# A change to a kernel

A Trainium2 kernel in raw Bass. Each change is traced through the code before it is run; then its result is given, and at the end why.

## The inputs

From the reference program:

~~~python
D_MODEL = 1024
BATCH = 1
SEQ = 2048
DEPTH = 1
ATTN_HEADS = 16
ATTN_KV_HEADS = 4
HEAD_DIM = 64
ATTN_WIDTH = ATTN_HEADS * HEAD_DIM
KV_WIDTH = ATTN_KV_HEADS * HEAD_DIM
WINDOW = 128
BLOCK = 128
REL_BUCKETS = 32
REL_MAX_DIST = 128
SSM_EXPAND = 2
SSM_WIDTH = SSM_EXPAND * D_MODEL
SSM_HEAD_DIM = 64
SSM_HEADS = SSM_WIDTH // SSM_HEAD_DIM
SSM_GROUPS = 4
SSM_HEADS_PER_GROUP = SSM_HEADS // SSM_GROUPS
SSM_STATE = 128
CONV_WIDTH = 4
CHUNK = 128
XBC_WIDTH = SSM_WIDTH + 2 * SSM_GROUPS * SSM_STATE
DT_MIN = 0.001
DT_MAX = 0.1
N_BRANCH = 2
IN_WIDTH = ATTN_WIDTH + 2 * KV_WIDTH + ATTN_WIDTH + SSM_WIDTH + XBC_WIDTH + SSM_HEADS + N_BRANCH * D_MODEL
EPS = 1e-6
kernel_name = "hybrid_swa_sink_ssd_gated_merge"
_drawn_inputs = setup_inputs
def setup_inputs(seed: int = 0) -> dict:
    key = jax.random.key(seed)
    ks = jax.random.split(key, 20)
    nrm = jax.random.normal
    L, D = DEPTH, D_MODEL
    dt0 = jnp.exp(jax.random.uniform(ks[12], (L, SSM_HEADS)) * (math.log(DT_MAX) - math.log(DT_MIN)) + math.log(DT_MIN))
    return {
        "x": nrm(ks[0], (BATCH, SEQ, D), jnp.float32),
        "c": nrm(ks[1], (BATCH, D), jnp.float32),
        "w_ada": nrm(ks[2], (L, D, 3 * D)) * (0.5 * D ** -0.5),
        "b_ada": 0.01 * nrm(ks[3], (L, 3 * D)),
        "norm_w": 1 + 0.02 * nrm(ks[4], (L, D)),
        "w_in": nrm(ks[5], (L, D, IN_WIDTH)) * D ** -0.5,
        "q_norm_w": 1 + 0.02 * nrm(ks[6], (L, HEAD_DIM)),
        "k_norm_w": 1 + 0.02 * nrm(ks[7], (L, HEAD_DIM)),
        "rel_bias": 0.5 * nrm(ks[8], (REL_BUCKETS, ATTN_HEADS)),
        "sinks": 0.5 * nrm(ks[9], (L, ATTN_HEADS)),
        "conv_w": nrm(ks[10], (L, CONV_WIDTH, XBC_WIDTH)) * CONV_WIDTH ** -0.5,
        "conv_b": 0.01 * nrm(ks[11], (L, XBC_WIDTH)),
        "dt_bias": dt0 + jnp.log(-jnp.expm1(-dt0)),
        "a_log": jnp.log(jax.random.uniform(ks[13], (L, SSM_HEADS), minval=1.0, maxval=16.0)),
        "d_skip": 1 + 0.1 * nrm(ks[14], (L, SSM_HEADS)),
        "ssm_norm_w": 1 + 0.02 * nrm(ks[15], (L, SSM_WIDTH)),
        "w_attn_proj": nrm(ks[16], (L, ATTN_WIDTH, D)) * ATTN_WIDTH ** -0.5,
        "w_ssm_proj": nrm(ks[17], (L, SSM_WIDTH, D)) * SSM_WIDTH ** -0.5,
        "w_out": nrm(ks[18], (L, D, D)) * D ** -0.5,
    }
def setup_inputs(seed=0):
    import zlib
    import numpy as np
    out = dict(_drawn_inputs(seed))
    spreads = {}
    factors = {'b_ada': 8.0,
     'norm_w': 8.0,
     'q_norm_w': 8.0,
     'k_norm_w': 8.0,
     'rel_bias': 7.942,
     'sinks': 200.0,
     'conv_b': 64.0,
     'd_skip': 200.0,
     'ssm_norm_w': 200.0}
    for name, (base, spread) in spreads.items():
        noise = np.random.default_rng([zlib.crc32(name.encode()), seed]).standard_normal(out[name].shape)
        drawn = base * np.exp(spread * noise) if base else spread * noise
        out[name] = __import__('jax').numpy.asarray(drawn.astype(out[name].dtype))
    for name, factor in factors.items():
        out[name] = (out[name] * factor).astype(out[name].dtype)
    return out
~~~

## The kernel

This version passes the check below. Parts that the changes do not touch are left out, as marked.

~~~python
import math
from contextlib import ExitStack
import numpy as np
import concourse.bass as bass
from concourse import mybir
F32, F32R, U32 = mybir.dt.float32, mybir.dt.float32r, mybir.dt.uint32
ALU, ACT, AX = mybir.AluOpType, mybir.ActivationFunctionType, mybir.AxisListType.X
P = 128
D = 1024
S = 2048
KT = D // P
H, KV, HD = 16, 4, 64
GRP = H // KV
SW, SH, SG, SN = 2048, 32, 4, 128
R = SH // SG
CW = 4
NBLK = S // P
# ... lines 18 to 20 left out
MM = 512
# ... lines 22 to 32 left out
NTILES = sum(k[2] for k in KINDS)
# ... lines 34 to 41 left out
def exists(n):
    return not isinstance(n, int) or n >= 0
# ... lines 44 to 50 left out
    return bass.AP(tensor=t.tensor, offset=offset, ap=ap)
def build(nc, a, out):
    scratch = {n: nc.dram_tensor("scr_" + n, (c * P, S), F32, kind="Internal").ap()
               for _, _, c, n in KINDS}
    scratch["attn"] = nc.dram_tensor("scr_attn", (D, S), F32, kind="Internal").ap()
    scratch["y"] = nc.dram_tensor("scr_y", (SW, S), F32, kind="Internal").ap()
    scratch["m"] = nc.dram_tensor("scr_m", (D, S), F32, kind="Internal").ap()
    scratch["rs"] = nc.dram_tensor("scr_rs", (SW // P, S), F32, kind="Internal").ap()
    scratch["rowcum"] = nc.dram_tensor("scr_rowcum", (NBLK * SH, P), F32, kind="Internal").ap()
    scratch["bias"] = nc.dram_tensor("scr_bias", (H, 2 * P), F32, kind="Internal").ap()
    with ExitStack() as ctx:
        def sb(n, s, d=F32):
            return ctx.enter_context(nc.sbuf_tensor(n, s, d))
        k = dict(
            ident=sb("ident", [P, P]), ones=sb("ones", [P, P]), headones=sb("headones", [P, P]),
            triu=sb("triu", [P, P]), tril=sb("tril", [P, P]), neg=sb("neg", [P, P]),
            negcur=sb("negcur", [P, P]),
            bias=sb("bias", [P, H, P]), sink=sb("sink", [P, H]),
# ... lines 69 to 71 left out
            dtb=sb("dtb", [SH, 1]), aneg=sb("aneg", [P, SH]), eps=sb("eps", [P, 1]),
        )
        setup(nc, a, scratch, k)
        with ExitStack() as hctx:
            h = [hctx.enter_context(nc.sbuf_tensor(n, [P, KT, S], F32R)) for n in ("h_hi", "h_lo")]
            normalise(nc, a, k, h)
# ... lines 78 to 84 stand in the diff
class Stage:
    def __init__(self, nc, name):
        self.nc, self.name, self.ctx = nc, name, ExitStack()
# ... lines 88 to 91 left out
    def sb(self, n, s, d=F32):
        return self.ctx.enter_context(self.nc.sbuf_tensor(f"{self.name}_{n}", s, d))
    def ps(self, n, s):
        return self.ctx.enter_context(self.nc.psum_tensor(f"{self.name}_psum_{n}", s, F32))
    def sem(self, n):
        return self.ctx.enter_context(self.nc.semaphore(f"{self.name}_{n}"))
    def block(self):
        return self.ctx.enter_context(self.nc.Block())
def setup(nc, a, scratch, k):
    with Stage(nc, "setup") as st:
# ... lines 102 to 110 left out
        small, onesem, wsem = st.sem("small_loaded"), st.sem("bias_in_loaded"), [st.sem("wada0_loaded"), st.sem("wada1_loaded")]
        consts = st.sem("consts_made")
        ctanh, silu, accd, modp, brp, brs, bst, bld, fin, al_e, chd, modd = [st.sem(n) for n in (
            "c_tanh", "c_silu", "ada_accumulated", "mod_product", "bias_rows_product", "bias_rows_copied",
            "bias_rows_stored", "skew_loaded", "columns_made", "a_exponential", "c_halved", "mod_made")]
        flipped, bias_made = st.sem("bias_flipped"), st.sem("bias_made")
# ... lines 117 to 228 left out
            nc.vector.tensor_scalar(k["gate"][:, :], mod[:, 2 * KT:3 * KT], 0.5, None, ALU.mult).then_inc(fin, 1)
# ... lines 230 to 236 left out
        x_loaded = [st.sem("x0_loaded"), st.sem("x1_loaded")]
# ... lines 238 to 249 left out
            def norm(t, b, j):
                act.wait_ge(x_loaded[b], 16 * j + 16)
                if exists(t - 2):
                    act.wait_ge(transposed, t - 1)
                nc.scalar.activation(xn[:, b, :], x[:, b, :], ACT.Square, accum_out=ss[:, b:b + 1]).then_inc(squares, 1)
                act.wait_ge(squares, t + 1)
                nc.scalar.activation(root[:, b:b + 1], ss[:, b:b + 1], ACT.Sqrt, bias=k["eps"][:, :], scale=1.0 / D).then_inc(rooted, 1)
                act.wait_ge(rstd_made, t + 1)
                nc.scalar.activation(xn[:, b, :], x[:, b, :], ACT.Copy, scale=rstd[:, b:b + 1]).then_inc(x_normed, 1)
                act.wait_ge(h_made, t + 1)
                nc.scalar.activation(h_hi[:, :, bass.ds(t * P, P)],
                                     h32[:, b, :].rearrange("p (k t) -> p k t", k=KT), ACT.Copy).then_inc(hi_made, 1)
# ... lines 262 to 269 left out
                    last = nc.tensor.transpose(tp[:, b, kk * P:(kk + 1) * P], xn[:, b, kk * P:(kk + 1) * P], k["ident"][:, :])
# ... lines 271 to 298 left out
        hi_made, lo_made, multiplied, squared, summed, res_begun, tapped, u_made, inverted, res_made, padded = [
            st.sem(n) for n in ("hi_made", "lo_made", "multiplied", "squared", "summed", "res_begun",
                                "tapped", "u_made", "inverted", "res_made", "padded")]
# ... lines 302 to 314 left out
        before = {}
# ... lines 316 to 416 left out
def decays(nc, scratch, k, dec):
    NCH = NBLK * SH
    TERMS = 8
    with Stage(nc, "decay") as st:
# ... lines 421 to 423 left out
        loaded, biased, turned, cumulated, v1, a1, stored, done = [st.sem(n) for n in (
# ... lines 425 to 427 left out
        def _(sp):
            sp.dma_start(dtt[:, :], scratch["dt"][0:SH, :]).then_inc(loaded, 16)
            sp.wait_ge(done, 1)
            sp.dma_start(scratch["rowcum"].rearrange("(m p) l -> p m l", p=P), rows[:, :, :]).then_inc(stored, 16)
            sp.wait_ge(stored, 16)
        @blk.tensor
        def _(pe):
            pe.wait_ge(biased, 1)
            for c in range(NBLK):
                last = nc.tensor.transpose(pt[:, c * SH:(c + 1) * SH], dtt[:, c * P:(c + 1) * P], k["ident"][0:SH, 0:SH])
            last.then_inc(turned, 1)
            pe.wait_ge(cumulated, 1)
            nc.tensor.matmul(pc[:, :], k["triu"][:, :], dta[:, :], start=True, stop=True)
            nc.tensor.matmul(pe_[:, :], k["ones"][:, :], dta[:, :], start=True, stop=True)
            for m in range(4):
                last = nc.tensor.matmul(pr[:, m, :], dta[:, m * P:(m + 1) * P], k["triu"][:, :], start=True, stop=True)
            last.then_inc(turned, 1)
        @blk.scalar
        def _(act):
            act.wait_ge(v1, 2)
            nc.scalar.activation(u[:, :], u[:, :], ACT.Exp, scale=-1.0).then_inc(a1, 1)
            act.wait_ge(turned, 2)
            nc.scalar.activation(dec["chunk"][:, :], pe_[:, :], ACT.Exp).then_inc(a1, 1)
            act.wait_ge(v1, 3 + 4 + TERMS + 3)
            nc.scalar.activation(dec["toend"][:, :], w[:, :], ACT.Exp).then_inc(a1, 1)
            act.wait_ge(a1, 3)
        @blk.vector
        def _(dve):
            dve.wait_ge(loaded, 16)
            nc.vector.tensor_scalar(dtt[:, :], dtt[:, :], k["dtb"][:, :], None, ALU.add).then_inc(biased, 1)
            dve.wait_ge(turned, 1)
            step = [0]
            def chain(ins):
                step[0] += 1
                ins.then_inc(v1, 1)
                dve.wait_ge(v1, step[0])
# ... lines 464 to 473 left out
            chain(nc.vector.scalar_tensor_tensor(w[:, :], w[:, :], 1.0, u[:, :], ALU.add, ALU.mult))
            chain(nc.vector.tensor_scalar(x[:, :], x[:, :], 0.0, None, ALU.max))
            chain(nc.vector.scalar_tensor_tensor(dec["dt"][:, :], w[:, :], 2.0, x[:, :], ALU.mult, ALU.add))
            assert step[0] == 3 + 4 + TERMS + 2
            nc.vector.tensor_tensor(dta[:, :].rearrange("p (c h) -> p c h", h=SH),
                                    dec["dt"][:, :].rearrange("p (c h) -> p c h", h=SH),
# ... lines 480 to 489 stand in the diff
    XT = R * HD // P
    PAIRS = GRP // 2
    UNITS = 2 * G
    TURNS = NBLK // 2
    with Stage(nc, "mix") as st:
        q = st.sb("q", [P, 2, PAIRS, P]); za = st.sb("za", [P, 2, PAIRS, P]); vt = st.sb("vt", [HD, 2, P])
        bias_cur = st.sb("bias_cur", [P, H, P]); bias_prev = st.sb("bias_prev", [P, H, P])
        keys = [st.sb(f"keys{g}", [P, 2, P]) for g in range(G)]
        vals = [[st.sb(f"vals{g}_{s}", [P, HD]) for s in range(2)] for g in range(G)]
        sc = st.sb("sc", [P, 2, GRP, P]); sp_ = st.sb("sp", [P, GRP, P]); probs = st.sb("probs", [P, GRP, P])
        pcur = st.sb("pcur", [P, GRP, P]); pprev = st.sb("pprev", [P, GRP, P]); carrier = st.sb("carrier", [P, 1])
        mx = st.sb("mx", [P, 2, GRP]); nmx = st.sb("nmx", [P, 2, GRP]); es = st.sb("es", [P, 2, GRP])
# ... lines 502 to 508 stand in the diff
        y = st.sb("y", [P, 2, XT, P]); ysq = st.sb("ysq", [P, XT, P]); ysum = st.sb("ysum", [P, P])
        logs = st.sb("logs", [P, NBLK * G]); rs = st.sb("rs", [P, NBLK * G]); rs_rows = st.sb("rs_rows", [NBLK * G, P])
        p_xt = st.ps("xt", [P, XT, P]); p_cb = st.ps("cb", [P, 4, P]); p_y = st.ps("y", [P, XT, P]); p_st = st.ps("st", [P, R, HD])
        a_loaded = [st.sem(f"attention_in{b}_loaded") for b in range(2)]
        s_loaded = [st.sem(f"scan_in{b}_loaded") for b in range(2)]
        o_stored = [st.sem(f"o{b}_stored") for b in range(2)]
# ... lines 515 to 537 stand in the diff
            with eng.Fori(1, TURNS - 1) as i:
                for m in range(UNITS):
                    step(i, m, UNITS)
            for m in range(UNITS):
                step(TURNS - 1, m, UNITS - 1 - m)
        def heads(t):
            return t.rearrange("q (half pair) k -> q half pair k", half=2)
        def loads(b, i, m):
            return i * (UNITS // 2) + (m // 2 + 1)
        @blk.sync
        def _(sp):
            def load_first(i, m):
                g, b, s = m % G, m % 2, m // G
                t = bass.ds((i * 2 + s) * P, P)
                src = scratch["rowcum"][bass.ds((i * 2 + s) * SH + g * R, R), :].rearrange("(o h) l -> o h l", o=1)
                sp.dma_start(row[:, b, :, :], src.to_broadcast([P, R, P])).then_inc(s_loaded[b], 16)
                sp.dma_start(bt[:, b, :], scratch["xbc"][SW + g * SN:SW + (g + 1) * SN, t]).then_inc(s_loaded[b], 16)
                sp.dma_start(ct[:, b, :], scratch["xbc"][SW + (SG + g) * SN:SW + (SG + g + 1) * SN, t]).then_inc(s_loaded[b], 16)
                sp.dma_start(q[:, b, :, :], scratch["q"][g * GRP * HD:(g + 1) * GRP * HD, t].rearrange("(c p) t -> p c t", p=P)).then_inc(a_loaded[b], 16)
# ... lines 557 to 567 stand in the diff
                             .rearrange("(c p) t -> p c t", p=P)).then_inc(za_loaded[b], 16)
            def step(i, m, left):
# ... lines 570 to 592 stand in the diff
            for s in range(2):
                for g in range(G):
                    r0 = (s * G + g) * TURNS
                    sp.dma_start(to[s, g], rs_rows[r0:r0 + TURNS, None, :].to_broadcast([TURNS, XT, P])).then_inc(rs_stored, 16)
            sp.wait_ge(rs_stored, 16 * 2 * G)
            for b in range(2):
                sp.wait_ge(o_stored[b], 16 * NBLK * G // 2)
                sp.wait_ge(y_stored[b], 16 * NBLK * G // 2)
        @blk.tensor
# ... lines 602 to 609 stand in the diff
                        pe.wait_ge(prev_biased, n - G)
                    else:
                        pe.wait_ge(cur_biased, n)
                both = exists(n - G)
                for h in range(GRP):
                    half, pair = h % 2, h // 2
                    r = slice(HD * half, HD * half + HD)
                    if both:
                        last = nc.tensor.matmul(score[:, half, pair, :, :], q[r, b, pair, :], keys[g][r, :, :], start=True, stop=True)
# ... lines 619 to 625 stand in the diff
                if exists(n - 1):
                    pe.wait_ge(p_copied, n)
# ... lines 628 to 637 stand in the diff
                if both:
                    pe.wait_ge(prev_made, n + 1 - G)
                for half in range(2):
                    to = p_av[HD * half:HD * half + HD, 0:PAIRS, :]
                    hs = slice(PAIRS * half, PAIRS * half + PAIRS)
                    last = nc.tensor.matmul(to, vals[g][s][:, :], pcur[:, hs, :], start=True, stop=not both)
# ... lines 644 to 680 stand in the diff
                if more:
# ... lines 682 to 698 stand in the diff
        def _(act):
# ... lines 700 to 717 stand in the diff
                    last = nc.scalar.activation(sc[:, b, h, :], sc[:, b, h, :], ACT.Exp, bias=nmx[:, b, h:h + 1], accum_out=den[:, b, h:h + 1])
# ... lines 719 to 739 stand in the diff
            act.wait_ge(logged, 1)
            nc.scalar.activation(rs[:, :], logs[:, :], ACT.Exp, scale=-0.5).then_inc(rstd_made, 1)
            act.wait_ge(rs_turned, 1)
            nc.scalar.activation(rs_rows[:, :], p_cb[0:NBLK * G, 0, :], ACT.Copy).then_inc(rs_copied, 1)
        @blk.gpsimd
        def _(pool):
            def end_inputs(i, m):
                n, g, b, s = i * UNITS + m, m % G, m % 2, m // G
                pool.wait_ge(ready, 1)
                pool.wait_ge(xdt_made, n + 1)
                if exists(n - 2):
                    pool.wait_ge(states_made, n - 1)
# ... lines 752 to 764 stand in the diff
                    pool.wait_ge(weighed, n)
                if m == 0:
                    nc.gpsimd.tensor_tensor(carrier[:, :], k["ones"][:, 0:1], k["ones"][:, 0:1], ALU.add)
                if exists(n - G):
                    nc.gpsimd.affine_select(out=pprev[:, :, :], in_=probs[:, :, :], compare_op=ALU.is_gt, fill=0.0, base=0,
# ... lines 770 to 793 stand in the diff
                    dve.wait_ge(cur_biased, n + 1)
                    dve.wait_ge(prev_biased, n + 1 - G)
                    nc.vector.tensor_tensor(sc[:, b, :, :], sc[:, b, :, :], sp_[:, :, :], ALU.max).then_inc(chosen, 1)
                    dve.wait_ge(chosen, n + 1 - G)
                dve.wait_ge(cur_biased, n + 1)
                nc.vector.tensor_reduce(mx[:, b, :], sc[:, b, :, :], AX, ALU.max).then_inc(maxed, 1)
                dve.wait_ge(maxed, n + 1)
                mxv, nmv, esv = (t[:, b, :].rearrange("q (half pair) -> q half pair", half=2) for t in (mx, nmx, es))
                sink = k["sink"][:, hs].rearrange("q (pair half) -> q half pair", half=2)
                nc.vector.tensor_tensor(mxv, mxv, sink, ALU.max).then_inc(sink_maxed, 1)
# ... lines 804 to 881 stand in the diff
def merge(nc, a, scratch, k, out):
    HALF = S // 2
# ... lines 884 to 889 left out
    with Stage(nc, "merge") as st:
        a_raw = st.sb("a_raw", [P, 2, HALF]); rs_row = st.sb("rs_row", [P, 2, HALF])
        rs_loaded = [st.sem(f"rs{b}_loaded") for b in range(2)]
# ... lines 893 to 901 left out
        w_loaded = [st.sem(f"w{b}_loaded") for b in range(2)]
        a_loaded = [st.sem(f"a{b}_loaded") for b in range(2)]
        side_loaded = [st.sem(f"side{b}_loaded") for b in range(2)]
        prev_loaded = [st.sem(f"prev{b}_loaded") for b in range(2)]
        stored = [st.sem(f"res{b}_stored") for b in range(2)]
        a_normed, w_hi_made, w_lo_made, a_hi_made, a_lo_made, multiplied, gated, out_gated, turned, res_made = [st.sem(n) for n in (
# ... lines 908 to 926 left out
        def _(sp):
            def chunk(c, b, h, p, j):
# ... lines 929 to 998 left out
                        last = nc.tensor.transpose(tok[:, b, t, :], prev[:, b, t * P:(t + 1) * P], k["ident"][:, :])
# ... lines 1000 to 1012 left out
            def step(n, b, h, p, j):
                if not (isinstance(n, int) and n == LAST):
                    if exists(n - 1):
                        act.wait_ge(multiplied, n)
                    high_w(1 - b, h + b)
                if p + 1 < len(PASSES):
                    high_a(n + KT, b, h + KT // 2, p + 1, j)
                if PASSES[p][1] == "out":
                    act.wait_ge(multiplied, n + 1)
                    nc.scalar.activation(prev[:, b, :], acc[:, b, :], ACT.Copy, scale=k["gate"][:, bass.ds(j, 1)]).then_inc(out_gated, 1)
# ... lines 1023 to 1047 left out
            def step(n, b, h, p, j):
                what = PASSES[p][1]
                if not (isinstance(n, int) and n == LAST):
                    low_w(n + 1, 1 - b)
                if p + 1 < len(PASSES):
                    norm_a(n + KT, b, h + KT // 2, p + 1, j)
                    low_a(n + KT, b, h + KT // 2, p + 1, j)
                dve.wait_ge(side_loaded[b], 16 * h + 16)
                if exists(n - 2):
                    dve.wait_ge(stored[b], 16 * h)
                if what == "out":
                    dve.wait_ge(turned, n - (OUT0 - 1))
                    nc.vector.tensor_tensor(res[:, b, :], tok[:, b, :, :].rearrange("p t c -> p (t c)"), side[:, b, :], ALU.add).then_inc(res_made, 1)
                    return
                dve.wait_ge(multiplied, n + 1)
                if what == "attn":
                    nc.vector.tensor_tensor(res[:, b, :], acc[:, b, :], side[:, b, :], ALU.mult).then_inc(res_made, 1)
                    return
                nc.vector.tensor_tensor(res[:, b, :], acc[:, b, :], side[:, b, :], ALU.mult).then_inc(gated, 1)
                seen = NJ * (1 + PASSES[p][0])
                dve.wait_ge(gated, n - (seen - 1))
                dve.wait_ge(prev_loaded[b], 16 * (h - (seen // 2 - 1)))
                nc.vector.tensor_tensor(res[:, b, :], res[:, b, :], prev[:, b, :], ALU.add).then_inc(res_made, 1)
# ... lines 1071 to 1078 left out
def columns(v, copies=1):
# ... lines 1080 to 1110 left out
~~~

## The check

Each version is built for the chip and then run in the instruction-level simulator with its race detector on. The run must end, and the outputs must be finite and agree with the reference within bounds. A version can fail by a data race, a semaphore race, a deadlock, NaN or inf, wrong values, a read of memory that it has not written, or a refusal by the build. The simulator fills memory that was never written with NaN and refuses most reads of bytes that still belong to an earlier tile.

## Change 1, to the kernel above

~~~diff
--- before.py
+++ after.py
@@ -78,7 +78,7 @@
             project(nc, a, scratch, k, h)
         with ExitStack() as dctx:
             dec = {n: dctx.enter_context(nc.sbuf_tensor("dec_" + n, [P, NBLK * SH], F32))
-                   for n in ("dt", "cum", "toend", "chunk")}
+                   for n in ("dt", "ncum", "toend", "chunk")}
             decays(nc, scratch, k, dec)
             mixers(nc, scratch, k, dec)
         merge(nc, a, scratch, k, out)
@@ -480,10 +480,10 @@
                                     k["aneg"][:, None, :].to_broadcast([P, NBLK, SH]), ALU.mult).then_inc(cumulated, 1)
             dve.wait_ge(turned, 2)
             nc.vector.tensor_copy(rows[:, :, :], pr[:, :, :]).then_inc(done, 1)
-            nc.vector.tensor_copy(dec["cum"][:, :], pc[:, :]).then_inc(done, 1)
+            nc.vector.tensor_scalar(dec["ncum"][:, :], pc[:, :], -1.0, None, ALU.mult).then_inc(done, 1)
             dve.wait_ge(done, 2)
             dve.wait_ge(a1, 2)
-            chain(nc.vector.tensor_tensor(w[:, :], pe_[:, :], dec["cum"][:, :], ALU.subtract))
+            chain(nc.vector.tensor_tensor(w[:, :], pe_[:, :], dec["ncum"][:, :], ALU.add))
 def mixers(nc, scratch, k, dec):
     assert KV == SG
     G = SG
@@ -502,7 +502,7 @@
         den = st.sb("den", [P, 2, GRP]); rden = st.sb("rden", [P, 2, GRP]); o = st.sb("o", [P, 2, PAIRS, P])
         score = st.ps("score", [P, 2, PAIRS, 2, P])
         p_pt = st.ps("pt", [P, GRP, P]); p_av = st.ps("av", [P, 4, P])
-        bt = st.sb("bt", [P, 2, P]); ct = st.sb("ct", [P, 2, P]); xt = st.sb("xt", [P, 2, XT, P]); zt = st.sb("zt", [P, 2, XT, P])
+        bt = st.sb("bt", [P, 2, P]); ct = st.sb("ct", [P, 2, P]); xt = st.sb("xt", [P, 4, XT, P]); zt = st.sb("zt", [P, 2, XT, P])
         row = st.sb("row", [P, 2, R, P]); seg = st.sb("seg", [P, 2, R, P]); cx = st.sb("cx", [P, 2, R, P])
         cbm = st.sb("cbm", [P, 2, P]); btok = st.sb("btok", [P, 2, P]); xdt = st.sb("xdt", [P, 2, R, HD]); xend = st.sb("xend", [P, 2, R, HD])
         state = [st.sb(f"state{g}", [P, R, HD]) for g in range(G)]
@@ -515,23 +515,25 @@
         y_stored = [st.sem(f"y{b}_stored") for b in range(2)]
         za_loaded = [st.sem(f"attention_gate{b}_loaded") for b in range(2)]
         x_loaded = [st.sem(f"scan_values{b}_loaded") for b in range(2)]
+        zm_loaded = [st.sem(f"scan_gate{b}_loaded") for b in range(2)]
         rs_stored = st.sem("rs_stored")
-        A_LOADS, S_LOADS, X_LOADS = 4 * 16, 3 * 16, 2 * 16
+        A_LOADS, S_LOADS = 4 * 16, 3 * 16
         ready, scored, v_turned, v_made, cur_biased, prev_biased, chosen, maxed, sink_maxed, negated, sink_shifted, exp_made, sink_exp, \
             denominated, inverted, normalised, p_turned, p_copied, cur_made, prev_made, weighed, gated = [st.sem(n) for n in (
                 "ready", "scored", "v_turned", "v_made", "cur_biased", "prev_biased", "chosen", "maxed", "sink_maxed", "negated",
                 "sink_shifted", "exp_made", "sink_exp", "denominated", "inverted", "normalised", "p_turned", "p_copied", "cur_made",
                 "prev_made", "weighed", "gated")]
-        cb_made, x_turned, b_turned, b_copied, seg_made, masked, xdt_made, xend_made, row_exp, seg_exp, c_scaled, m_made, y_made, \
+        cb_made, x_turned, b_turned, b_copied, masked, xdt_made, xend_made, row_exp, seg_exp, c_scaled, m_made, y_made, \
             states_made, decayed, state_new, skipped, z_gated, squared, halved, y_added, y_summed, logged, rstd_made, rs_turned, rs_copied = [st.sem(n) for n in (
-                "cb_made", "x_turned", "b_turned", "b_copied", "seg_made", "masked", "xdt_made", "xend_made", "row_exp", "seg_exp",
+                "cb_made", "x_turned", "b_turned", "b_copied", "masked", "xdt_made", "xend_made", "row_exp", "seg_exp",
                 "c_scaled", "m_made", "y_made", "states_made", "decayed", "state_new", "skipped", "z_gated", "squared", "halved",
                 "y_added", "y_summed", "logged", "rstd_made", "rs_turned", "rs_copied")]
         blk = st.block()
         p_sums = p_cb[:, 2, 0:NBLK * G].rearrange("p (s g i) -> p s g i", s=2, g=G)
         b_psum = p_st[:, 0:P // HD, :].rearrange("p r d -> p (r d)")
+        v_psum = p_st[:, P // HD, :]
         def ahead(i, m, by):
-            return (i, m + by) if m + by < UNITS else (i + 1, m + by - UNITS)
+            return i + (m + by) // UNITS, (m + by) % UNITS
         def steps(eng, step):
             for m in range(UNITS):
                 step(0, m, UNITS)
@@ -557,11 +559,11 @@
                 sp.dma_start(keys[g][0:HD, s, :], scratch["k"][g * HD:(g + 1) * HD, t]).then_inc(a_loaded[b], 16)
                 sp.dma_start(keys[g][HD:P, s, :], scratch["k"][g * HD:(g + 1) * HD, t]).then_inc(a_loaded[b], 16)
                 sp.dma_start(vt[:, b, :], scratch["v"][g * HD:(g + 1) * HD, t]).then_inc(a_loaded[b], 16)
-            def load_values(i, m):
+                sp.dma_start(xt[:, m % 4, :, :], scratch["xbc"][g * R * HD:(g + 1) * R * HD, t].rearrange("(c p) t -> p c t", p=P)).then_inc(x_loaded[b], 16)
+            def load_scan_gate(i, m):
                 g, b, s = m % G, m % 2, m // G
-                t, xr = bass.ds((i * 2 + s) * P, P), slice(g * R * HD, (g + 1) * R * HD)
-                sp.dma_start(xt[:, b, :, :], scratch["xbc"][xr, t].rearrange("(c p) t -> p c t", p=P)).then_inc(x_loaded[b], 16)
-                sp.dma_start(zt[:, b, :, :], scratch["zm"][xr, t].rearrange("(c p) t -> p c t", p=P)).then_inc(x_loaded[b], 16)
+                sp.dma_start(zt[:, b, :, :], scratch["zm"][g * R * HD:(g + 1) * R * HD, bass.ds((i * 2 + s) * P, P)]
+                             .rearrange("(c p) t -> p c t", p=P)).then_inc(zm_loaded[b], 16)
             def load_gate(i, m):
                 g, b, s = m % G, m % 2, m // G
                 sp.dma_start(za[:, b, :, :], scratch["za"][g * GRP * HD:(g + 1) * GRP * HD, bass.ds((i * 2 + s) * P, P)]
@@ -570,23 +572,23 @@
                 n, g, b, s = i * UNITS + m, m % G, m % 2, m // G
                 t = bass.ds((i * 2 + s) * P, P)
                 if left >= 2:
-                    sp.wait_ge(b_turned, n + 1)
-                    sp.wait_ge(seg_made, n + 1)
+                    sp.wait_ge(v_turned, n + 1)
+                    sp.wait_ge(seg_exp, n + 1)
                     sp.wait_ge(c_scaled, n + 1)
                     load_first(*ahead(i, m, 2))
                 sp.wait_ge(ready, 1)
-                sp.wait_ge(z_gated, n + 1)
-                sp.dma_start(scratch["y"][g * R * HD:(g + 1) * R * HD, t].rearrange("(c p) t -> p c t", p=P), y[:, b, :, :]).then_inc(y_stored[b], 16)
-                if left >= 2:
-                    load_values(*ahead(i, m, 2))
                 sp.wait_ge(gated, n + 1)
                 sp.dma_start(scratch["attn"][g * GRP * HD:(g + 1) * GRP * HD, t].rearrange("(c p) t -> p c t", p=P), o[:, b, :, :]).then_inc(o_stored[b], 16)
                 if left >= 2:
                     load_gate(*ahead(i, m, 2))
+                sp.wait_ge(z_gated, n + 1)
+                sp.dma_start(scratch["y"][g * R * HD:(g + 1) * R * HD, t].rearrange("(c p) t -> p c t", p=P), y[:, b, :, :]).then_inc(y_stored[b], 16)
+                if left >= 2:
+                    load_scan_gate(*ahead(i, m, 2))
             for m in range(2):
                 load_first(0, m)
-                load_values(0, m)
                 load_gate(0, m)
+                load_scan_gate(0, m)
             steps(sp, step)
             sp.wait_ge(rs_copied, 1)
             to = scratch["rs"].rearrange("(g c) (i s t) -> s g i c t", c=XT, s=2, t=P)
@@ -602,8 +604,6 @@
         def _(pe):
             def scores(i, m):
                 n, g, b, s = i * UNITS + m, m % G, m % 2, m // G
-                if exists(n - 2):
-                    pe.wait_ge(gated, n - 1)
                 pe.wait_ge(a_loaded[b], A_LOADS * loads(b, i, m))
                 if exists(n - 1):
                     if exists(n - 1 - G):
@@ -619,7 +619,25 @@
                     else:
                         last = nc.tensor.matmul(score[:, half, pair, s, :], q[r, b, pair, :], keys[g][r, s, :], start=True, stop=True)
                 last.then_inc(scored, 1)
-                nc.tensor.transpose(p_av[:, 2, 0:HD], vt[:, b, :], k["ident"][0:HD, 0:HD]).then_inc(v_turned, 1)
+            def prepare(i, m):
+                n, b = i * UNITS + m, m % 2
+                pe.wait_ge(s_loaded[b], S_LOADS * loads(b, i, m))
+                if exists(n - 1):
+                    pe.wait_ge(masked, n)
+                nc.tensor.matmul(p_cb[:, 0, :], bt[:, b, :], ct[:, b, :], start=True, stop=True).then_inc(cb_made, 1)
+                if exists(n - 1):
+                    pe.wait_ge(xdt_made, n)
+                pe.wait_ge(x_loaded[b], 16 * loads(b, i, m))
+                for c in range(XT):
+                    last = nc.tensor.transpose(p_xt[:, c, :], xt[:, m % 4, c, :], k["ident"][:, :])
+                last.then_inc(x_turned, 1)
+                if exists(n - 2):
+                    pe.wait_ge(state_new, n + (G - 1))
+                elif exists(n - 1):
+                    pe.wait_ge(b_copied, n)
+                    pe.wait_ge(v_made, n)
+                nc.tensor.transpose(b_psum, bt[:, b, :], k["ident"][:, :]).then_inc(b_turned, 1)
+                nc.tensor.transpose(v_psum, vt[:, b, :], k["ident"][0:HD, 0:HD]).then_inc(v_turned, 1)
             def turn_p(i, m):
                 n, b = i * UNITS + m, m % 2
                 pe.wait_ge(normalised, n + 1)
@@ -628,10 +646,26 @@
                 for h in range(GRP):
                     last = nc.tensor.transpose(p_pt[:, h, :], sc[:, b, h, :], k["ident"][:, :])
                 last.then_inc(p_turned, 1)
-            def weigh(i, m, more):
+            def outputs(i, m, more):
+                n, g, b = i * UNITS + m, m % G, m % 2
+                pe.wait_ge(xdt_made, n + 1)
+                pe.wait_ge(m_made, n + 1)
+                pe.wait_ge(c_scaled, n + 1)
+                pe.wait_ge(state_new, n + 1)
+                if exists(n - 1):
+                    pe.wait_ge(skipped, n)
+                for r in range(R):
+                    to = p_y[HD * (r % 2):HD * (r % 2) + HD, r // 2, :]
+                    nc.tensor.matmul(to, xdt[:, b, r, :], seg[:, b, r, :], start=True, stop=False)
+                    last = nc.tensor.matmul(to, state[g][:, r, :], cx[:, b, r, :], start=False, stop=True)
+                last.then_inc(y_made, 1)
+                pe.wait_ge(b_copied, n + (2 if more else 1))
+                pe.wait_ge(v_made, n + (2 if more else 1))
+                pe.wait_ge(xend_made, n + 1)
+                nc.tensor.matmul(p_st[:, :, :], btok[:, b, :], xend[:, b, :, :], start=True, stop=True).then_inc(states_made, 1)
+            def weigh(i, m):
                 n, g, s = i * UNITS + m, m % G, m // G
                 both = exists(n - G)
-                pe.wait_ge(v_made, n + (2 if more else 1))
                 if exists(n - 1):
                     pe.wait_ge(gated, n)
                 pe.wait_ge(cur_made, n + 1)
@@ -644,37 +678,6 @@
                     if both:
                         last = nc.tensor.matmul(to, vals[g][1 - s][:, :], pprev[:, hs, :], start=False, stop=True)
                 last.then_inc(weighed, 1)
-            def prepare(i, m):
-                n, b = i * UNITS + m, m % 2
-                pe.wait_ge(s_loaded[b], S_LOADS * loads(b, i, m))
-                if exists(n - 1):
-                    pe.wait_ge(masked, n)
-                nc.tensor.matmul(p_cb[:, 0, :], bt[:, b, :], ct[:, b, :], start=True, stop=True).then_inc(cb_made, 1)
-                if exists(n - 1):
-                    pe.wait_ge(xdt_made, n)
-                pe.wait_ge(x_loaded[b], X_LOADS * loads(b, i, m))
-                for c in range(XT):
-                    last = nc.tensor.transpose(p_xt[:, c, :], xt[:, b, c, :], k["ident"][:, :])
-                last.then_inc(x_turned, 1)
-                if exists(n - 1):
-                    pe.wait_ge(state_new, n + G)
-                nc.tensor.transpose(b_psum, bt[:, b, :], k["ident"][:, :]).then_inc(b_turned, 1)
-            def outputs(i, m):
-                n, g, b = i * UNITS + m, m % G, m % 2
-                pe.wait_ge(xdt_made, n + 1)
-                pe.wait_ge(m_made, n + 1)
-                pe.wait_ge(c_scaled, n + 1)
-                pe.wait_ge(state_new, n + 1)
-                if exists(n - 1):
-                    pe.wait_ge(skipped, n)
-                for r in range(R):
-                    to = p_y[HD * (r % 2):HD * (r % 2) + HD, r // 2, :]
-                    nc.tensor.matmul(to, xdt[:, b, r, :], seg[:, b, r, :], start=True, stop=False)
-                    last = nc.tensor.matmul(to, state[g][:, r, :], cx[:, b, r, :], start=False, stop=True)
-                last.then_inc(y_made, 1)
-                pe.wait_ge(b_copied, n + 1)
-                pe.wait_ge(xend_made, n + 1)
-                nc.tensor.matmul(p_st[:, :, :], btok[:, b, :], xend[:, b, :, :], start=True, stop=True).then_inc(states_made, 1)
             def norm(i, m, more):
                 n = i * UNITS + m
                 pe.wait_ge(y_added, n + 1)
@@ -682,17 +685,20 @@
                     pe.wait_ge(masked, n + 2)
                 nc.tensor.matmul(p_sums[:, m // G, m % G, bass.ds(i, 1)], ysum[:, :], k["ones"][:, 0:1], start=True, stop=True).then_inc(y_summed, 1)
             def step(i, m, left):
-                outputs(i, m)
                 turn_p(i, m)
-                if left:
-                    scores(*ahead(i, m, 1))
-                    prepare(*ahead(i, m, 1))
-                weigh(i, m, left)
-                norm(i, m, left)
+                outputs(i, m, left)
+                weigh(i, m)
+                if exists(i * UNITS + m - 1):
+                    norm(*ahead(i, m, -1), left)
+                if left >= 2:
+                    scores(*ahead(i, m, 2))
+                    prepare(*ahead(i, m, 2))
             pe.wait_ge(ready, 1)
-            scores(0, 0)
-            prepare(0, 0)
+            for m in range(2):
+                scores(0, m)
+                prepare(0, m)
             steps(pe, step)
+            norm(TURNS - 1, UNITS - 1, 0)
             pe.wait_ge(rstd_made, 1)
             nc.tensor.transpose(p_cb[0:NBLK * G, 0, :], rs[:, :], k["ident"][:, :]).then_inc(rs_turned, 1)
         @blk.scalar
@@ -700,18 +706,19 @@
             def copies(i, m):
                 n, g, b, s = i * UNITS + m, m % G, m % 2, m // G
                 act.wait_ge(v_turned, n + 1)
-                nc.scalar.activation(vals[g][s][:, :], p_av[:, 2, 0:HD], ACT.Copy).then_inc(v_made, 1)
+                nc.scalar.activation(vals[g][s][:, :], v_psum, ACT.Copy).then_inc(v_made, 1)
                 act.wait_ge(b_turned, n + 1)
                 nc.scalar.activation(btok[:, b, :], b_psum, ACT.Copy).then_inc(b_copied, 1)
-                act.wait_ge(seg_made, n + 1)
-                nc.scalar.activation(seg[:, b, :, :], seg[:, b, :, :], ACT.Exp).then_inc(seg_exp, 1)
-            def row_exponential(i, m):
-                n, b = i * UNITS + m, m % 2
+            def exponentials(i, m):
+                n, g, b, s = i * UNITS + m, m % G, m % 2, m // G
                 act.wait_ge(s_loaded[b], S_LOADS * loads(b, i, m))
                 if exists(n - 2):
                     act.wait_ge(y_made, n - 1)
                 nc.scalar.activation(cx[:, b, :, :], row[:, b, :, :], ACT.Exp).then_inc(row_exp, 1)
-            def step(i, m, left):
+                for r in range(R):
+                    last = nc.scalar.activation(seg[:, b, r, :], row[:, b, r, :], ACT.Exp, bias=dec["ncum"][:, bass.ds((i * 2 + s) * SH + (g * R + r), 1)])
+                last.then_inc(seg_exp, 1)
+            def probabilities(i, m):
                 n, b = i * UNITS + m, m % 2
                 act.wait_ge(negated, n + 1)
                 for h in range(GRP):
@@ -719,21 +726,36 @@
                 last.then_inc(exp_made, 1)
                 act.wait_ge(sink_shifted, n + 1)
                 nc.scalar.activation(es[:, b, :], es[:, b, :], ACT.Exp).then_inc(sink_exp, 1)
-                if left:
-                    row_exponential(*ahead(i, m, 1))
+                act.wait_ge(inverted, n + 1)
+                act.wait_ge(exp_made, n + 1)
+                for h in range(GRP):
+                    last = nc.scalar.activation(sc[:, b, h, :], sc[:, b, h, :], ACT.Copy, scale=rden[:, b, h:h + 1])
+                last.then_inc(normalised, 1)
+            def square(i, m):
+                n, b = i * UNITS + m, m % 2
+                act.wait_ge(z_gated, n + 1)
+                if exists(n - 1):
+                    act.wait_ge(y_added, n)
+                nc.scalar.activation(ysq[:, :, :], y[:, b, :, :], ACT.Square).then_inc(squared, 1)
+            def step(i, m, left):
+                n, b = i * UNITS + m, m % 2
                 act.wait_ge(p_turned, n + 1)
                 if exists(n - 1):
                     act.wait_ge(cur_made, n)
                 nc.scalar.activation(probs[:, :, :], p_pt[:, :, :], ACT.Copy).then_inc(p_copied, 1)
-                act.wait_ge(z_gated, n + 1)
                 if exists(n - 1):
-                    act.wait_ge(halved, n)
-                nc.scalar.activation(ysq[:, :, :], y[:, b, :, :], ACT.Square).then_inc(squared, 1)
+                    square(*ahead(i, m, -1))
                 if left:
-                    copies(*ahead(i, m, 1))
-            row_exponential(0, 0)
+                    exponentials(*ahead(i, m, 1))
+                    probabilities(*ahead(i, m, 1))
+                if left >= 2:
+                    copies(*ahead(i, m, 2))
             copies(0, 0)
+            exponentials(0, 0)
+            probabilities(0, 0)
+            copies(0, 1)
             steps(act, step)
+            square(TURNS - 1, UNITS - 1)
             act.wait_ge(y_summed, NBLK * G)
             act.wait_ge(masked, NBLK * G)
             nc.scalar.activation(logs[:, :], p_cb[:, 2, 0:NBLK * G], ACT.Ln, bias=k["eps"][:, :], scale=1.0 / (R * HD)).then_inc(logged, 1)
@@ -752,13 +774,8 @@
                 nc.gpsimd.tensor_tensor(xend[:, b, :, :], xdt[:, b, :, :],
                                         dec["toend"][:, bass.ds((i * 2 + s) * SH + g * R, R)][:, :, None].to_broadcast([P, R, HD]),
                                         ALU.mult).then_inc(xend_made, 1)
-            def step(i, m, left):
-                n, g, b, s = i * UNITS + m, m % G, m % 2, m // G
-                pool.wait_ge(ready, 1)
-                pool.wait_ge(y_made, n + 1)
-                nc.gpsimd.tensor_tensor(state[g][:, :, :], state[g][:, :, :],
-                                        dec["chunk"][:, bass.ds((i * 2 + s) * SH + g * R, R)][:, :, None].to_broadcast([P, R, HD]),
-                                        ALU.mult).then_inc(decayed, 1)
+            def masks(i, m):
+                n = i * UNITS + m
                 pool.wait_ge(ready, 1)
                 pool.wait_ge(p_copied, n + 1)
                 if exists(n - 1):
@@ -770,24 +787,51 @@
                                             pattern=[[0, GRP], [-1, P]], channel_multiplier=1).then_inc(prev_made, 1)
                 nc.gpsimd.affine_select(out=pcur[:, :, :], in_=probs[:, :, :], compare_op=ALU.is_ge, fill=0.0, base=0,
                                         pattern=[[0, GRP], [1, P]], channel_multiplier=-1).then_inc(cur_made, 1)
+            def sum_squares(i, m):
+                n = i * UNITS + m
                 pool.wait_ge(squared, n + 1)
                 nc.gpsimd.tensor_tensor(ysq[:, 0:XT // 2, :], ysq[:, 0:XT // 2, :], ysq[:, XT // 2:XT, :], ALU.add).then_inc(halved, 1)
                 pool.wait_ge(halved, n + 1)
                 if exists(n - 1):
                     pool.wait_ge(y_summed, n)
                 nc.gpsimd.tensor_tensor(ysum[:, :], ysq[:, 0, :], ysq[:, 1, :], ALU.add).then_inc(y_added, 1)
+            def decay(i, m):
+                n, g, s = i * UNITS + m, m % G, m // G
+                pool.wait_ge(ready, 1)
+                pool.wait_ge(y_made, n + 1)
+                nc.gpsimd.tensor_tensor(state[g][:, :, :], state[g][:, :, :],
+                                        dec["chunk"][:, bass.ds((i * 2 + s) * SH + g * R, R)][:, :, None].to_broadcast([P, R, HD]),
+                                        ALU.mult).then_inc(decayed, 1)
+            def step(i, m, left):
+                masks(i, m)
+                if exists(i * UNITS + m - 1):
+                    sum_squares(*ahead(i, m, -1))
                 if left:
                     end_inputs(*ahead(i, m, 1))
+                decay(i, m)
             end_inputs(0, 0)
             steps(pool, step)
+            sum_squares(TURNS - 1, UNITS - 1)
             pool.wait_ge(y_added, NBLK * G)
         @blk.vector
         def _(dve):
-            def softmax_in(i, m):
+            def scan_inputs(i, m):
+                n, g, b, s = i * UNITS + m, m % G, m % 2, m // G
+                dve.wait_ge(cb_made, n + 1)
+                nc.vector.tensor_tensor(cbm[:, b, :], p_cb[:, 0, :], k["triu"][:, :], ALU.mult).then_inc(masked, 1)
+                dve.wait_ge(x_turned, n + 1)
+                if exists(n - 2):
+                    dve.wait_ge(xend_made, n - 1)
+                    dve.wait_ge(y_made, n - 1)
+                nc.vector.tensor_tensor(xdt[:, b, :, :], p_xt[:, :, :].rearrange("p c (h d) -> p (c h) d", d=HD),
+                                        dec["dt"][:, bass.ds((i * 2 + s) * SH + g * R, R)][:, :, None].to_broadcast([P, R, HD]), ALU.mult).then_inc(xdt_made, 1)
+            def maxima(i, m):
                 n, g, b, s = i * UNITS + m, m % G, m % 2, m // G
                 hs = slice(g * GRP, (g + 1) * GRP)
                 bcv, bpv = (t[:, hs, :].rearrange("q (pair half) k -> q half pair k", half=2) for t in (bias_cur, bias_prev))
                 dve.wait_ge(scored, n + 1)
+                if exists(n - 2):
+                    dve.wait_ge(p_turned, n - 1)
                 nc.vector.tensor_tensor(heads(sc[:, b, :, :]), score[:, :, :, s, :], bcv, ALU.add).then_inc(cur_biased, 1)
                 if exists(n - G):
                     nc.vector.tensor_tensor(heads(sp_[:, :, :]), score[:, :, :, 1 - s, :], bpv, ALU.add).then_inc(prev_biased, 1)
@@ -804,78 +848,69 @@
                 dve.wait_ge(sink_maxed, n + 1)
                 nc.vector.tensor_scalar(nmx[:, b, :], mx[:, b, :], -1.0, None, ALU.mult).then_inc(negated, 1)
                 nc.vector.tensor_tensor(esv, sink, mxv, ALU.subtract).then_inc(sink_shifted, 1)
-            def softmax_out(i, m):
+            def denominators(i, m):
                 n, b = i * UNITS + m, m % 2
                 dve.wait_ge(exp_made, n + 1)
                 dve.wait_ge(sink_exp, n + 1)
                 nc.vector.tensor_tensor(den[:, b, :], den[:, b, :], es[:, b, :], ALU.add).then_inc(denominated, 1)
                 dve.wait_ge(denominated, n + 1)
                 nc.vector.reciprocal(rden[:, b, :], den[:, b, :]).then_inc(inverted, 1)
-                dve.wait_ge(inverted, n + 1)
-                nc.vector.tensor_tensor(sc[:, b, :, :], sc[:, b, :, :], rden[:, b, :, None].to_broadcast([P, GRP, P]), ALU.mult).then_inc(normalised, 1)
-            def gate(i, m):
-                n, b = i * UNITS + m, m % 2
-                dve.wait_ge(weighed, n + 1)
-                dve.wait_ge(za_loaded[b], 16 * loads(b, i, m))
-                if exists(n - 2):
-                    dve.wait_ge(o_stored[b], 16 * (i * (UNITS // 2) + m // 2))
-                nc.vector.tensor_tensor(o[:, b, :, :], p_av[:, 0:PAIRS, :], za[:, b, :, :], ALU.mult).then_inc(gated, 1)
-            def segments(i, m):
-                n, g, b, s = i * UNITS + m, m % G, m % 2, m // G
-                dve.wait_ge(s_loaded[b], S_LOADS * loads(b, i, m))
-                if exists(n - 2):
-                    dve.wait_ge(y_made, n - 1)
-                for r in range(R):
-                    last = nc.vector.tensor_scalar(seg[:, b, r, :], row[:, b, r, :], dec["cum"][:, bass.ds((i * 2 + s) * SH + (g * R + r), 1)], 0.0,
-                                                   ALU.subtract, ALU.min)
-                last.then_inc(seg_made, 1)
-                dve.wait_ge(cb_made, n + 1)
-                nc.vector.tensor_tensor(cbm[:, b, :], p_cb[:, 0, :], k["triu"][:, :], ALU.mult).then_inc(masked, 1)
-                dve.wait_ge(x_turned, n + 1)
-                if exists(n - 2):
-                    dve.wait_ge(xend_made, n - 1)
-                nc.vector.tensor_tensor(xdt[:, b, :, :], p_xt[:, :, :].rearrange("p c (h d) -> p (c h) d", d=HD),
-                                        dec["dt"][:, bass.ds((i * 2 + s) * SH + g * R, R)][:, :, None].to_broadcast([P, R, HD]), ALU.mult).then_inc(xdt_made, 1)
             def scaled(i, m):
                 n, b = i * UNITS + m, m % 2
                 dve.wait_ge(row_exp, n + 1)
                 nc.vector.tensor_tensor(cx[:, b, :, :], cx[:, b, :, :], ct[:, b, None, :].to_broadcast([P, R, P]), ALU.mult).then_inc(c_scaled, 1)
                 dve.wait_ge(seg_exp, n + 1)
                 dve.wait_ge(masked, n + 1)
-                nc.vector.tensor_tensor(seg[:, b, :, :], seg[:, b, :, :], cbm[:, b, None, :].to_broadcast([P, R, P]), ALU.mult).then_inc(m_made, 1)
-            def outputs(i, m):
+                nc.vector.scalar_tensor_tensor(seg[:, b, :, :], seg[:, b, :, :], 1.0, cbm[:, b, None, :].to_broadcast([P, R, P]),
+                                               ALU.min, ALU.mult).then_inc(m_made, 1)
+            def skip(i, m):
                 n, g, b = i * UNITS + m, m % G, m % 2
                 dve.wait_ge(y_made, n + 1)
-                dve.wait_ge(x_loaded[b], X_LOADS * loads(b, i, m))
+                dve.wait_ge(x_loaded[b], 16 * loads(b, i, m))
                 if exists(n - 2):
                     dve.wait_ge(squared, n - 1)
                     dve.wait_ge(y_stored[b], 16 * (i * (UNITS // 2) + m // 2))
                 for c in range(XT):
-                    last = nc.vector.scalar_tensor_tensor(y[:, b, c, :], xt[:, b, c, :], k["dskip"][:, g * XT + c:g * XT + c + 1], p_y[:, c, :],
+                    last = nc.vector.scalar_tensor_tensor(y[:, b, c, :], xt[:, m % 4, c, :], k["dskip"][:, g * XT + c:g * XT + c + 1], p_y[:, c, :],
                                                           ALU.mult, ALU.add)
                 last.then_inc(skipped, 1)
-                dve.wait_ge(skipped, n + 1)
-                nc.vector.tensor_tensor(y[:, b, :, :], y[:, b, :, :], zt[:, b, :, :], ALU.mult).then_inc(z_gated, 1)
+            def new_state(i, m):
+                n, g = i * UNITS + m, m % G
                 dve.wait_ge(states_made, n + 1)
                 dve.wait_ge(decayed, n + 1)
                 nc.vector.tensor_tensor(state[g][:, :, :], state[g][:, :, :], p_st[:, :, :], ALU.add).then_inc(state_new, 1)
+            def gate(i, m):
+                n, b = i * UNITS + m, m % 2
+                dve.wait_ge(weighed, n + 1)
+                dve.wait_ge(za_loaded[b], 16 * loads(b, i, m))
+                if exists(n - 2):
+                    dve.wait_ge(o_stored[b], 16 * (i * (UNITS // 2) + m // 2))
+                nc.vector.tensor_tensor(o[:, b, :, :], p_av[:, 0:PAIRS, :], za[:, b, :, :], ALU.mult).then_inc(gated, 1)
+            def gate_scan(i, m):
+                n, b = i * UNITS + m, m % 2
+                dve.wait_ge(skipped, n + 1)
+                dve.wait_ge(zm_loaded[b], 16 * loads(b, i, m))
+                nc.vector.tensor_tensor(y[:, b, :, :], y[:, b, :, :], zt[:, b, :, :], ALU.mult).then_inc(z_gated, 1)
             def step(i, m, left):
-                softmax_out(i, m)
-                outputs(i, m)
                 if left:
-                    segments(*ahead(i, m, 1))
-                    softmax_in(*ahead(i, m, 1))
+                    scan_inputs(*ahead(i, m, 1))
+                    maxima(*ahead(i, m, 1))
+                skip(i, m)
+                new_state(i, m)
                 gate(i, m)
                 if left:
+                    denominators(*ahead(i, m, 1))
                     scaled(*ahead(i, m, 1))
+                gate_scan(i, m)
             for g in range(G):
                 nc.vector.memset(state[g][:, :, :], 0.0).then_inc(state_new, 1)
             nc.vector.tensor_tensor(bias_cur[:, :, :], k["bias"][:, :, :], k["neg"][:, None, :].to_broadcast([P, H, P]), ALU.add).then_inc(ready, 1)
             nc.vector.tensor_tensor(bias_prev[:, :, :], k["bias"][:, :, :], k["negcur"][:, None, :].to_broadcast([P, H, P]), ALU.add).then_inc(ready, 1)
             dve.wait_ge(state_new, G)
             dve.wait_ge(ready, 2)
-            segments(0, 0)
-            softmax_in(0, 0)
+            scan_inputs(0, 0)
+            maxima(0, 0)
+            denominators(0, 0)
             scaled(0, 0)
             steps(dve, step)
             dve.wait_ge(state_new, G + NBLK * G)
~~~

### Trace

1. The diff, in order:
   - `dec["cum"]` becomes `dec["ncum"]`, -1 times `pc`; `w` uses ADD.
   - `xt` gets four slots; `x_loaded` counts only `xt`, `zm_loaded` counts `zt`; `seg_made` goes.
   - `v_psum` is `p_st[:, 2, :]`; `ahead` uses floor division.
   - SP: `xt` load moves into `load_first`; store order changes.
   - PE: `scores` and `prepare` run two units ahead; `norm` runs one unit late.
   - ACT: takes the decay subtraction, as the Exp's bias, and the normalising; `square` is late.
   - Pool: `masks`, late `sum_squares`, `decay` last.
   - DVE: `seg` is clamped after Exp by `ALU.min` with 1.0; step order changes.

2. `ncum`. Written once by `nc.vector.tensor_scalar(dec["ncum"]...)`, with `done` waited before the ADD. pe_ + (-cum) equals the old subtraction. In `mixers` the only reader is the ACT bias, `bass.ds((i * 2 + s) * SH + (g * R + r), 1)`: last unit 15*32+24+7 = 511, inside 512 columns. A [P,1] bias is legal for ScalarE.

3. `ahead`. by=-1 at m=0 gives (i-1, 7); by=2 at m=6 gives (i+1, 0). At i=0, m=0, `exists(-1)` is false. In the last turn left=7-m, so `left >= 2` stops at m=5. Indices close.

4. `xt`. Unit n+2 overwrites the slot of unit n-2. Its load waits `c_scaled` n+1; `scaled(n)` is in DVE step n-1, after step n-2's `gate_scan` waited `skipped` n-1. PE reads of that slot precede `v_turned` n+1. On `x_loaded[b]`, PE has met the count for unit n before `v_turned` lets SP issue unit n+2, so a later increment cannot stand in for a missing one. Closed.

5. Other loads. `bt`, `vt`, `q` and `keys` are last read by PE before `v_turned` n+1. `row` is covered by `seg_exp`, `ct` by `c_scaled` and the PE count. `zt` is reloaded after `z_gated`. Closed.

6. The p_st bank. For n=1, `prepare` waits `b_copied` 1 and `v_made` 1. For n=2, state_new >= 5 means unit 0 is added (4 memsets + 1). `outputs(n)` waits `b_copied` and `v_made` n+2 before its states matmul, so ACT has left the bank. On the last unit `more` is 0 and the count is 64. `copies(n)` waits `v_turned` and `b_turned`. Closed.

7. Buffers with two slots. `seg` and `cx`: `exponentials(n)` waits `y_made` n-1. `sc`: `maxima` waits `p_turned` n-1. `btok`: the b transpose for n follows the states matmul of n-2 on PE. `cbm`: `skip(n-2)` has waited for the y whose matmuls waited `m_made` n-1, the product that read it. `ysq`: `square` waits `y_added`. All ordered.

8. Deadlock? In step n, DVE does `scan_inputs` and `maxima` for n+1, needing PE products issued in step n-1; `skip(n)` needs `outputs(n)`, whose inputs came in step n-1. Pool's `decay(n)` follows `end_inputs(n+1)`, fed by `xdt_made` at the head of DVE's step. ACT's `inverted` n+2 comes after DVE's `gate(n)`, which needs Pool masks from `p_copied` n+1, already issued. No cycle.

9. Exp without the earlier clamp. Above the diagonal row - cum is positive. With `norm_w` times 8 and A up to 16, the sum over 128 positions plausibly passes 88, so `seg` may hold inf. DVE then takes min(inf, 1.0) = 1.0 and multiplies by `cbm`, zero there from `triu`. The value reaching the matmul is finite and right. Whether an inf held only in `seg` counts as a failure is not settled by the stated check, which names outputs; this stays a risk.

10. The p_cb bank. [P,4,P] fp32 is 2 KiB: one bank holds both the cb product (`p_cb[:, 0, :]`) and `p_sums` (`p_cb[:, 2, ...]`). Does the delayed `norm` still keep its write apart from DVE's read? It waits `y_added` n+1 and, if more, `masked` n+2, n being the unit passed. Before, step N ran `prepare(N+1)` then `norm(N)`: masked N+2 covered unit N+1, the newest cb product. Now step N calls `norm(N-1)`, so the wait is masked >= N+1, units 0..N only. But `prepare(N+1)` was already issued in step N-1. DVE's read of that product, `nc.vector.tensor_tensor(cbm[:, b, :], p_cb[:, 0, :]...)`, opens DVE step N.

11. Real numbers, N=1: the preamble issues cb products 0 and 1, PE step 0 ends with `prepare(2)`. PE step 1 runs `norm(0)`, waiting `y_added` 1 and `masked` 2. DVE step 1 opens with the mask of unit 2, which makes `masked` 3. Middle, N=20: `norm(19)` waits 21; the open read, of unit 21, makes 22. N=62: `norm(61)` waits 63; the read of unit 63 makes 64. N=63: no read remains, and `m_made` 64 covers the last mask.

12. Does another wait order them? In PE step N before the write of `norm(N-1)`, besides `masked`: `normalised` N+1, `p_copied` N, `xdt_made` N+1, `m_made` N+1, `c_scaled` N+1, `state_new` N+1, `skipped` N, `b_copied` and `v_made` N+2, `xend_made` N+1, `gated` N, `cur_made` N+1, `prev_made` N-3 (from N=4), `y_added` N. The DVE events behind these end in DVE step N-1; `y_added` N traces to `z_gated` of N-1, the DVE instruction just before the open read. The copies of N+1 depend on PE transposes, not on the mask. `prepare(N+2)` does wait masked N+2, but after `norm`. In the other direction, the DVE read waits only `cb_made` N+2, earlier on PE. Nothing orders the pair.

13. The bytes differ, but the Trainium skill's PSUM page says that TensorE writing and VectorE reading one bank and quadrant together is a collision even at disjoint columns, and asks for a semaphore guard by bank. Both use all 128 partitions. In usual timing the mask ends well before the square and Pool adds feed `norm`, so actual overlap is unlikely; the missing order is there in every middle step.

14. Weighing: buffer slots, counts and progress close. The p_cb pair lacks a happens-before edge from step 1 to step 62 and is the strongest fault. The transient inf in `seg` comes second, since the clamp removes it before use. The forecast is a data race on the p_cb bank, with some chance that timing alone lets it through.

Verdict before the run: it fails with a data race (chance of passing: 27 in 100).

### Result

The version produced NaN or inf.

~~~text
NonfiniteError: dt.float32@mix_row_set:[[2048, 128], [1, 128]]_acted has 6579 nonfinite elements, 40.155029296875%
~~~

## Trying a fix

Step 9 found this. `mix_row`, with partition step 2048, is an ACT input; biased `ACT.Exp` leaves 6579 of 128*128 elements nonfinite. `ALU.min` with 1.0 comes too late. The clamp must precede Exp: ACT can form `Relu(cum - row)`, then Exp with scale -1.

~~~diff
--- before.py
+++ after.py
@@ -79,5 +79,5 @@
         with ExitStack() as dctx:
             dec = {n: dctx.enter_context(nc.sbuf_tensor("dec_" + n, [P, NBLK * SH], F32))
-                   for n in ("dt", "ncum", "toend", "chunk")}
+                   for n in ("dt", "cum", "toend", "chunk")}
             decays(nc, scratch, k, dec)
             mixers(nc, scratch, k, dec)
@@ -481,8 +481,8 @@
             dve.wait_ge(turned, 2)
             nc.vector.tensor_copy(rows[:, :, :], pr[:, :, :]).then_inc(done, 1)
-            nc.vector.tensor_scalar(dec["ncum"][:, :], pc[:, :], -1.0, None, ALU.mult).then_inc(done, 1)
+            nc.vector.tensor_copy(dec["cum"][:, :], pc[:, :]).then_inc(done, 1)
             dve.wait_ge(done, 2)
             dve.wait_ge(a1, 2)
-            chain(nc.vector.tensor_tensor(w[:, :], pe_[:, :], dec["ncum"][:, :], ALU.add))
+            chain(nc.vector.tensor_tensor(w[:, :], pe_[:, :], dec["cum"][:, :], ALU.subtract))
 def mixers(nc, scratch, k, dec):
     assert KV == SG
@@ -518,4 +518,5 @@
         zm_loaded = [st.sem(f"scan_gate{b}_loaded") for b in range(2)]
         rs_stored = st.sem("rs_stored")
+        seg_made = st.sem("seg_made")
         A_LOADS, S_LOADS = 4 * 16, 3 * 16
         ready, scored, v_turned, v_made, cur_biased, prev_biased, chosen, maxed, sink_maxed, negated, sink_shifted, exp_made, sink_exp, \
@@ -717,6 +718,8 @@
                 nc.scalar.activation(cx[:, b, :, :], row[:, b, :, :], ACT.Exp).then_inc(row_exp, 1)
                 for r in range(R):
-                    last = nc.scalar.activation(seg[:, b, r, :], row[:, b, r, :], ACT.Exp, bias=dec["ncum"][:, bass.ds((i * 2 + s) * SH + (g * R + r), 1)])
-                last.then_inc(seg_exp, 1)
+                    last = nc.scalar.activation(seg[:, b, r, :], row[:, b, r, :], ACT.Relu, bias=dec["cum"][:, bass.ds((i * 2 + s) * SH + (g * R + r), 1)], scale=-1.0)
+                last.then_inc(seg_made, 1)
+                act.wait_ge(seg_made, n + 1)
+                nc.scalar.activation(seg[:, b, :, :], seg[:, b, :, :], ACT.Exp, scale=-1.0).then_inc(seg_exp, 1)
             def probabilities(i, m):
                 n, b = i * UNITS + m, m % 2
~~~

Exp now gets a value of at most 0, so it cannot overflow, and the unmasked half keeps exp(row - cum). `seg_made` reaches n + 1 once per unit, on ACT alone, and orders Relu before Exp; `seg_exp` still follows the last read of `row`. The main risk is the `p_cb` bank pair of steps 10 to 13, which this patch leaves alone and which the nonfinite stop may have hidden. Chance of passing: 62 in 100.

The patched version failed with a data race.

~~~text
PsumBankConflict: PSUM bank conflict (core 0): PE WRITE(mix_psum_cb) and the earlier DVE READ(mix_psum_cb) both use PSUM bank 5, partitions 0-31, and nothing orders them: the earlier instruction is DVE instruction #379 and engine PE is only synchronized with DVE instructions through #378. Two engines may not access one 2048-byte PSUM bank within the same 32-partition quadrant at the same time, reads included and whether or not their bytes overlap (here partitions 0-127 on DVE and 0-127 on PE): the bank is one single-ported RAM per partition and the hardware does not arbitrate. On trn2 the NEFF runs to completion and NRT reports TRAINIUM_NC_ERROR_TYPE_PSUM_COLLISION (NRT_EXEC_COMPLETED_WITH_ERR, code 1004), a colliding read can return corrupted data and a colliding Activation or DVE write is mostly dropped; measured for every pairing of a PE write, an Activation read or write and a DVE read or write in one block, clean across quadrants and across banks. Order the two with a semaphore wait, or put them on different banks. (neuron-cc's scheduler fences such pairs, in a pass concourse do
~~~

### A second try, on top of the first

The first fault is gone; the fault of steps 10 to 13, which it hid, now shows. `PE WRITE(mix_psum_cb)` is the `p_sums` matmul of `norm`, likely at its first call. The earlier read, DVE instruction #379, is likely the mask of unit 2 that opens DVE step 1, while PE is ordered only through #378. In step N, PE calls `norm(N-1)`, whose wait on `masked` is for N+1 and covers units 0 to N. The product of unit N+1 was issued in step N-1, and its mask makes `masked` N+2. The change delayed `norm` by a unit and left `n + 2` as it was. The wait has to be `n + 3`. It belongs in `norm`: waiting there orders the write behind the newest open read, and the bank stays shared.

~~~diff
--- before.py
+++ after.py
@@ -684,5 +684,5 @@
                 pe.wait_ge(y_added, n + 1)
                 if more:
-                    pe.wait_ge(masked, n + 2)
+                    pe.wait_ge(masked, n + 3)
                 nc.tensor.matmul(p_sums[:, m // G, m % G, bass.ds(i, 1)], ysum[:, :], k["ones"][:, 0:1], start=True, stop=True).then_inc(y_summed, 1)
             def step(i, m, left):
~~~

`norm(N-1)` now waits for `masked` N+2, which covers the last product issued; the next one comes after it on PE. No cycle arises: that mask needs only `cb_made` N+2 and the end of DVE step N-1. At N=62 the wait is for 64, the total; at N=63 `more` is 0 and `m_made` covers it. The other banks recount clean. Values and a fault further on remain the risk. Chance of passing: 86 in 100.

The patched version passed the check.

The pass confirms that `Relu` before Exp removes the nonfinite values and that `n + 3` orders the pair the second message names; it was not run on a chip. Both faults are cured. The patch gives up the negated `ncum` and the single ACT pass per head, adding a whole-tile Exp and a wait, and `norm` may no longer overlap that mask. The `ALU.min` with 1.0 stays, now nearly idle.

## Why change 1 failed

Two rules decide the case. The check lists "NaN or inf" among its failures without limiting it to the outputs, so the result of an ACT instruction counts, and a later `ALU.min` cannot save it. Before the change, `ALU.subtract, ALU.min` with 0.0 in DVE kept Exp's argument at or below zero. On a chip the arithmetic of change 1 would likely come out right, since min gives 1.0 and `cbm` is zero there. That fault is therefore the checker's objection to an intermediate value, and the move of the clamp answers that objection; neither version was run on a chip.

The second rule is the Trainium skill's, on its PSUM page: two engines on one bank and quadrant need a semaphore between them, whichever columns they touch. Before the change `norm(N)` waited for `masked` N+2 after `prepare(N+1)` in the same step, so the wait covered the newest product. The same `n + 2`, called with the unit before, fell one short. A TensorE write that overlapped the VectorE read would be a real collision on a chip.

The trace in hindsight. Step 9 reached the first cause, then let it go: "Whether an inf held only in `seg` counts as a failure is not settled by the stated check, which names outputs". It weighed only the sentence on outputs; the next sentence of the check lists "NaN or inf" without naming them. The removed `ALU.subtract, ALU.min` and the biased Exp showed the risk before the run.

Step 9 also placed the overflow above the diagonal. With partition q and column l, row - cum is positive where l is below q, which is below the diagonal, in 8128 of 16384 places. There `triu` is zero, as the cumulative product with `k["triu"]` shows.

Steps 10 to 12 hold, and the second run reported the pair they describe. Step 14 ranked that race first; the inf stopped the run before it was reported. Its allowance that "timing alone lets it through" does not fit the check, which reports a missing order rather than an actual overlap.

To carry over. When a clamp moves from before an exponential to after it, check the exponential's largest argument over the masked places too, since a check that inspects intermediate results fails there even if the later min and mask would remove the inf. When a call is moved a unit later, recount its waits against the newest work already issued.
